# A change to a kernel

A Trainium2 kernel in raw Bass. Each change is traced through the code before it is run; then its result is given, and at the end why.

## The inputs

From the reference program:

~~~python
D_MODEL = 1024
BATCH = 1
SEQ = 512
DEPTH = 2
N_MIXERS = 2
N_POOL_LAYERS = (DEPTH + 1) // 2
N_ATTN_LAYERS = DEPTH // 2
POOL_WINDOWS = (2, 4, 8, 16)
N_POOL_GROUPS = len(POOL_WINDOWS)
POOL_GC = D_MODEL // N_POOL_GROUPS
HEAD_DIM = 64
N_HEADS = D_MODEL // HEAD_DIM
N_KV_HEADS = 4
N_GROUPS = N_HEADS // N_KV_HEADS
WINDOW = 128
BLOCK = 128
QKV_DIM = (N_HEADS + 2 * N_KV_HEADS) * HEAD_DIM
D_FF = 2816
CONV_W = 3
RMS_EPS = 1e-6
DEPTH_2 = 1
N_MIXERS_2 = 4
D_FF_2 = 4 * D_MODEL
CONV_KERNEL = 31
SHORT_CONV = 3
FOX_HEADS = 16
FOX_HEAD_DIM = D_MODEL // FOX_HEADS
Q_BLOCK = 128
GLA_HEADS = 4
GLA_DK = D_MODEL // 2
GLA_DV = D_MODEL
GLA_DK_HEAD = GLA_DK // GLA_HEADS
GLA_DV_HEAD = GLA_DV // GLA_HEADS
GLA_GATE_RANK = 16
GLA_TAU = 16.0
GLA_CHUNK = 64
_drawn_inputs = setup_inputs
def setup_inputs(seed=0):
    out = dict(first_inputs(seed))
    for name, value in second_inputs(seed + 1).items():
        if name != "x":
            out[name + "_2"] = value
    return out
def setup_inputs(seed=0):
    import zlib
    import numpy as np
    out = dict(_drawn_inputs(seed))
    spreads = {}
    factors = {'attn_b_qkv': 3.691,
     'attn_sinks': 3.156,
     'ffn_conv_b': 3.04,
     'a_b_in_2': 4.511,
     'a_ln_b_2': 5.132,
     'a_b_out_2': 3.093}
    for name, (base, spread) in spreads.items():
        noise = np.random.default_rng([zlib.crc32(name.encode()), seed]).standard_normal(out[name].shape)
        drawn = base * np.exp(spread * noise) if base else spread * noise
        out[name] = jnp.asarray(drawn.astype(out[name].dtype))
    for name, factor in factors.items():
        out[name] = (out[name] * factor).astype(out[name].dtype)
    return out
~~~

## The kernel

This version passes the check below. Parts that the changes do not touch are left out, as marked.

~~~python
from contextlib import ExitStack
import numpy as np
import concourse.bass as bass
from concourse import mybir
F32 = mybir.dt.float32
F32R = mybir.dt.float32r
ALU = mybir.AluOpType
ACT = mybir.ActivationFunctionType
AX_X = mybir.AxisListType.X
P = 128
D = 1024
T = 512
C = D // P
NBLK = T // P
EPS = 1e-6
WINDOWS = (2, 4, 8, 16)
PAD = max(WINDOWS)
HEADS, KV, HD = 16, 4, 64
REP = HEADS // KV
FF_PAIRS = 2816 // P
# ... lines 21 to 27 stand in the diff
SLOTS = 4
AHEAD = 3
KT = 8
MASKED = -1.0e30
OVERLAY = 17584
MIX_STEPS = 16
VEC_PARTS = [("pool_b", C), ("pool_scale", C), ("g_mix0", C), ("g_mix1", C), ("g_ffn0", C), ("g_ffn1", C),
             ("g_final", C), ("g_mix2", C), ("g_mlp2", C), ("b_qkv", 12), ("b_in", 2 * C), ("conv_b", C),
             ("ln_g", C), ("ln_b", C), ("b_out", C), ("sinks", HEADS), ("glu", 2 * FF_PAIRS * 8),
             ("conv_w", C * TAPS)]
VEC = {}
_at = 0
for _name, _n in VEC_PARTS:
    VEC[_name] = _at
    _at += _n
VEC_COLS = _at
CST_DIST, CST_INV, CST_ID = 0, 2 * P, 2 * P + PAD
CST_COLS = CST_ID + P
SLOPE = [float(np.float32(2.0 ** (-8.0 / HEADS * (h + 1)))) for h in range(HEADS)]
QKV_ORDER = (8, 10, 0, 1, 2, 3, 9, 11, 4, 5, 6, 7)
FIRST_UNITS = 6
STEPS = [(pr, n, ih) for pr in range(2) for n in range(NBLK) for ih in range(2)]
QKV_SLOT_TILES, WO_SLOT_TILES = 7, 8
WO_SLOT = 7
WO_HALVES = [(kh, th, c) for kh in range(2) for th in range(2) for c in range(C)]
SPLIT_SLOT = {0: (9,), 1: (10,), 2: (11,), 4: (12,), 5: (13,), 6: (14,), 7: (15,), 12: (16,), 13: (17,), 14: (18,), 15: (19,)}
QKV_EVICT_SLOT = {1: 6, 3: 8}
QKV_EVICT_EARLY = {3: 7, 5: 9, 6: 10, 7: 11}
QKV_OUT_SLOT = {2: 6, 3: 7, 4: 8, 5: 9, 6: 10, 7: 11}
V1_SLOT = 4
HALF_SLOT = 16
class Phase:
    def __init__(self, name, weights, units, tiles, unit, chain):
        self.name, self.weights, self.units, self.tiles = name, weights, units, tiles
        self.unit, self.chain = unit, chain
        self.end_chain = chain + (2 * units if name == "pool" else units)
def plan(w):
    phases, unit, chain = {}, 0, 0
# ... lines 66 to 103 left out
    if peel_last:
        step(n - 1)
def build(nc, xT, vec_in, cst_in, w_in, out):
    ph, UNITS, CHAINS = plan(w_in)
    order = list(ph.values())
    with ExitStack() as ctx:
        def sb(name, shape, dt=F32, scope=ctx):
            return scope.enter_context(nc.sbuf_tensor(name, shape, dt))
        def sem(name):
            return ctx.enter_context(nc.semaphore(name))
        whi = sb("whi", [P, SLOTS, KT * P], F32R)
        wlo = sb("wlo", [P, SLOTS, KT * P], F32R)
        xh = sb("xh", [P, C, T], F32R)
        xl = sb("xl", [P, C, T], F32R)
        with ExitStack() as own:
            ahi = sb("ahi", [P, 2, 8, T], F32R, own)
            alo = sb("alo", [P, 2, 8, T], F32R, own)
        with ExitStack() as own:
            zT = sb("zT", [P, 4, NBLK, 2 * P], F32, own)
            wg = sb("wg", [P, 4, 2, 2 * P], F32, own)
            near = sb("near", [P, 5, PAD + P + PAD], F32, own)
            mix = sb("mix", [P, 2, 4, P + PAD], F32, own)
            mixed = sb("mixed", [P, NBLK, 4, P + PAD], F32, own)
            pick = sb("pick", [P, NBLK, NBLK], F32, own)
            rms4 = sb("rms4", [P, NBLK], F32, own)
            rinv4 = sb("rinv4", [P, NBLK], F32, own)
        with ExitStack() as own:
            ohi = sb("ohi", [P, C, T], F32R, own)
        with ExitStack() as own:
            qkvT = sb("qkvT", [P, 12, T], F32, own)
            olo = sb("olo", [P, C, T], F32R, own)
            vt = sb("vt", [P, NBLK, 2, P], F32, own)
            prob = sb("prob", [P, 3, REP, 2 * P], F32, own)
            pT = sb("pT", [P, 2, 2, REP * P], F32, own)
            stat = sb("stat", [P, 6, NBLK * KV, REP], F32, own)
        with ExitStack() as own:
            ylo = sb("ylo", [P, C, T], F32R, own)
            yhi = sb("yhi", [P, C, T], F32R, own)
# ... lines 142 to 153 stand in the diff
        raw = sb("raw", [P, SLOTS, KT * P])
        vec = sb("vec", [P, VEC_COLS])
        cst = sb("cst", [P, CST_COLS])
        ones = sb("ones", [P, P])
        eps = sb("eps", [P, 5])
        gfm = sb("gfm", [P, C])
        pbs = sb("pbs", [P, C])
        q_scale = sb("q_scale", [P, C])
        r1 = sb("r1", [P, T])
        rms = sb("rms", [P, T])
        rinv = sb("rinv", [P, T])
        ssum = sb("ssum", [P, 2, T])
        sq = sb("sq", [P, 2, T])
        u = sb("u", [P, 4, 2 + T])
        tmp = sb("tmp", [P, 4, T])
        gate = sb("gate", [P, 2, T])
        prod = sb("prod", [P, 2, T])
        bank = [ctx.enter_context(nc.psum_tensor(f"bank{b}", [P, T], F32)) for b in range(8)]
        acc = bank[0:4]
        norm = bank[4:6]
        taps = bank[5]
        x_in = [sem(f"x_in{q}") for q in range(4)]
        head_loaded = sem("head_loaded")
        vec_loaded = sem("vec_loaded")
        cst_loaded = sem("cst_loaded")
        w_loaded = [sem(f"w_loaded{s}") for s in range(SLOTS)]
        hi_done = sem("hi_done")
        lo_done = sem("lo_done")
        chain_done = sem("chain_done")
        acc_free = sem("acc_free")
        setup = sem("setup")
        xh_ready = sem("xh_ready")
        xl_ready = sem("xl_ready")
        sq_ready = sem("sq_ready")
        squared = sem("squared")
        pair_summed = sem("pair_summed")
        ssum_ready = sem("ssum_ready")
        norm_done = sem("norm_done")
        rms_ready = sem("rms_ready")
        rinv_ready = sem("rinv_ready")
        near_steps = sem("near_steps")
        mix_steps = sem("mix_steps")
        mixed_act = sem("mixed_act")
        mixed_dve = sem("mixed_dve")
        mean_ready = sem("mean_ready")
        res_biased = sem("res_biased")
        pooled = sem("pooled")
        tap2_done = sem("tap2_done")
        tap1_done = sem("tap1_done")
        tap0_done = sem("tap0_done")
        gate_ready = sem("gate_ready")
        prod_ready = sem("prod_ready")
        act_hi = sem("act_hi")
        act_lo = sem("act_lo")
        qkv_ready = sem("qkv_ready")
        vT_done = sem("vT_done")
        v_ready = sem("v_ready")
        scores_done = sem("scores_done")
        wo_done = sem("wo_done")
        wo_free = sem("wo_free")
        q_scales = sem("q_scales")
        biased = sem("biased")
        max_steps = sem("max_steps")
        exp_done = sem("exp_done")
        den_steps = sem("den_steps")
        pT_done = sem("pT_done")
        pT_ready = sem("pT_ready")
        pv_done = sem("pv_done")
        p_scaled = sem("p_scaled")
        o_hi = sem("o_hi")
        o_lo = sem("o_lo")
# ... lines 225 to 233 stand in the diff
        tapped_steps = sem("tapped_steps")
        tap_steps = sem("tap_steps")
        late_steps = sem("late_steps")
        hv_ready = sem("hv_ready")
        mean_done = sem("mean_done")
        xc_ready = sem("xc_ready")
        xcsq_ready = sem("xcsq_ready")
        early_pair = sem("early_pair")
        late_sums = sem("late_sums")
        sqsum_done = sem("sqsum_done")
        ln_scaled = sem("ln_scaled")
        ln_silu = sem("ln_silu")
        ln_hi = sem("ln_hi")
        ln_lo = sem("ln_lo")
        stored = sem("stored")
        ident = cst[:, CST_ID:CST_ID + P]
        def v(name, e=0):
            return col(vec, VEC[name] + e)
        qb, qs = pbs, q_scale
        dist = cst[:, CST_DIST:CST_DIST + 2 * P]
        def o_at(t, s):
            pr, n, ih = STEPS[s]
            return t[:, 4 * pr:4 * pr + 4, n * P:(n + 1) * P].rearrange("p (h i) q -> p h i q", h=2)[:, :, ih, :]
        def wo_unit_end(j):
            return WO_HALVES[j][1] == 1 and WO_HALVES[j][2] % 2 == 1
        def wo_ends(j):
            return sum(wo_unit_end(i) for i in range(j + 1))
        def wait_wo_evicted(eng, j):
            if wo_unit_end(j):
                eng.wait_ge(acc_free, ph["wo"].chain + wo_ends(j))
            else:
                eng.wait_ge(wo_free, j + 1 - wo_ends(j))
        def square_of(c):
            return sq[:, c] if c < 2 else tmp[:, c - 2] if c < 6 else gate[:, c - 6]
        on = slice(PAD, PAD + P + PAD)
        NORMS = ["pool", "ffn0", "qkv", "ffn1", "ain", "mlp"]
        GAIN = {"pool": "g_mix0", "ffn0": "g_ffn0", "qkv": "g_mix1", "ffn1": "g_ffn1", "mlp": "g_mlp2"}
# ... lines 271 to 291 left out
        def _(sp):
# ... lines 293 to 322 left out
            last = ph["mlp_down3"]
            for c in range(C):
                sp.wait_ge(acc_free, last.chain + c + 1)
# ... lines 326 to 328 left out
        def _(pool):
            pool.wait_ge(setup, 1)
            pool.wait_ge(cst_loaded, 16)
            nc.gpsimd.tensor_copy(near[:, 0, PAD:PAD + P], ident).then_inc(near_steps, 1)
# ... lines 333 to 361 left out
            for c in range(C):
                if c >= 2:
                    pool.wait_ge(hv_ready, c - 1)
                for k in range(1, POOL_TAPS[c]):
                    a = tapped[:, made % PARTS, :] if k == 1 else prod[:, c % 2, :]
# ... lines 367 to 369 left out
                    nc.gpsimd.tensor_tensor(prod[:, c % 2, :], a, tapped[:, (made + k) % PARTS, :], ALU.add)\
# ... lines 371 to 377 left out
        def _(pe):
            def three(out_, hi, lo, mh, ml, first, last):
                nc.tensor.matmul(out_, hi, mh, start=first, stop=False)
                nc.tensor.matmul(out_, hi, ml, start=False, stop=False)
                return nc.tensor.matmul(out_, lo, mh, start=False, stop=last)
            def chain(p, i, k, hi, lo):
# ... lines 384 to 386 left out
                for t in range(p.tiles):
                    w = slice(t * P, (t + 1) * P)
                    mm = three(acc[k][:], whi[:, k, w], wlo[:, k, w], hi[:, t, :], lo[:, t, :],
                               t == 0, t == p.tiles - 1)
                mm.then_inc(chain_done, 1)
            def first_chains(name, norm_name, n=2):
# ... lines 393 to 395 left out
                for t in range(C):
# ... lines 397 to 402 left out
                    for k in range(n):
                        mm = three(acc[k][:], whi[:, k, w], wlo[:, k, w], xh[:, t, :], xl[:, t, :],
                                   t == 0, t == C - 1)
                        if t == C - 1:
                            mm.then_inc(chain_done, 1)
# ... lines 408 to 436 left out
            def project_pooled(g):
                pe.wait_ge(x_in[g], 16)
                pe.wait_ge(lo_done, g + 1)
                for h in range(2):
# ... lines 441 to 443 left out
                    for e in range(2):
                        b = 2 * h + e
                        for t in range(2):
                            mm = nc.tensor.matmul(acc[n % 4][:, e * 2 * P:(e + 1) * 2 * P],
                                                  res[:, 2 * g + t, b * P:(b + 1) * P], wg[:, g, t, :],
                                                  start=(t == 0), stop=(t == 1))
                    mm.then_inc(chain_done, 1)
            def token_sums(g):
                pe.wait_ge(pair_summed, g + 1)
                for b in range(NBLK):
                    mm = nc.tensor.matmul(norm[0][:, 0:NBLK], square_of(2 * g)[:, b * P:(b + 1) * P], pick[:, b, :],
                                          start=(g == 0 and b == 0), stop=(g == 3 and b == NBLK - 1))
                if g == 3:
                    mm.then_inc(sqsum_done, 1)
            def window_mean(c):
# ... lines 459 to 463 left out
                for b in range(NBLK):
                    w = slice(o * P, (o + 1) * P)
                    mm = nc.tensor.matmul(bank[4 + c % 4][:, b * P:(b + 1) * P], zT[:, g, b, w],
                                          mixed[:, b, g, 0:P], start=True, stop=(b == 0))
                    if b:
                        mm = nc.tensor.matmul(bank[4 + c % 4][:, b * P:b * P + WINDOWS[g]], zT[:, g, b - 1, w],
                                              mixed[:, b - 1, g, P:P + WINDOWS[g]], start=False, stop=True)
                mm.then_inc(mean_ready, 1)
# ... lines 472 to 489 left out
            def scores(s):
# ... lines 491 to 495 left out
                for i in range(2):
                    for half in range(2):
                        rows = slice(HD * half, HD * (half + 1))
                        mm = nc.tensor.matmul(acc[2 + half][:, i * 2 * P + k0:(i + 1) * 2 * P],
# ... lines 500 to 502 left out
                mm.then_inc(scores_done, 1)
            def transposes(s):
# ... lines 505 to 508 left out
                for b in range(keys(n) // P, 2):
                    for j in range(REP):
                        mm = nc.tensor.transpose(bank[4 + b][:, j * P:(j + 1) * P],
                                                 prob[:, s % 3, j, b * P:(b + 1) * P], ident)
                mm.then_inc(pT_done, 1)
            def values(s):
# ... lines 515 to 520 left out
                for half in range(2):
                    for b in range(b0, 2):
                        for i in range(2):
                            j = 2 * half + i
                            mm = nc.tensor.matmul(bank[6][HD * i:HD * (i + 1), half * P:(half + 1) * P],
                                                  vt[:, n - 1 + b, pr, HD * half:HD * (half + 1)],
                                                  pT[:, s % 2, b, j * P:(j + 1) * P], start=(b == b0), stop=(b == 1))
                mm.then_inc(pv_done, 1)
            def value_transposes(pr):
# ... lines 530 to 532 left out
                for n in range(NBLK):
                    mm = nc.tensor.transpose(bank[7][:, n * P:(n + 1) * P],
                                             qkvT[:, 10 + pr, n * P:(n + 1) * P], ident)
                mm.then_inc(vT_done, 1)
            def qkv_tile(x):
# ... lines 538 to 542 left out
                mm = three(acc[u % 2][:], whi[:, k, w], wlo[:, k, w], xh[:, t, :], xl[:, t, :], t == 0, t == C - 1)
                if t == C - 1:
                    mm.then_inc(chain_done, 1)
            def wo_tile(x):
# ... lines 547 to 561 left out
                        wait_wo_evicted(pe, j - 4 if last_pass and c >= 4 else j - 2)
                mm = three(at[:, 0:2 * P], whi[:, k, w], wlo[:, k, w], ohi[:, 4 * kh + t, tok_],
                           olo[:, 4 * kh + t, tok_], t == 0, t == 3)
                if t == 3:
                    mm.then_inc(chain_done if wo_unit_end(j) else wo_done, 1)
            qkv_left, wo_left = iter(range(8 * (12 - FIRST_UNITS))), iter(range(4 * len(WO_HALVES)))
            def dense(s):
                if s < WO_SLOT:
                    for _, x in zip(range(QKV_SLOT_TILES), qkv_left):
                        qkv_tile(x)
                else:
                    for _ in range(WO_SLOT_TILES):
                        wo_tile(next(wo_left))
            last = len(STEPS) - 1
            first_chains("qkv", "qkv")
            chain(p, 0, 2, xh, xl)
            chain(p, 0, 3, xh, xl)
            pe.wait_ge(cst_loaded, 16)
            value_transposes(0)
            chain(p, 1, 0, xh, xl)
            chain(p, 1, 1, xh, xl)
            for s in range(last + 4):
                if s == 0:
                    dense(s)
                if s <= last:
                    scores(s)
                if 0 <= s - 2 <= last:
                    transposes(s - 2)
                if s == V1_SLOT:
                    value_transposes(1)
                if s >= 3:
                    values(s - 3)
                if s:
                    dense(s)
            for x in wo_left:
                wo_tile(x)
            wait_wo_evicted(pe, len(WO_HALVES) - 3)
            feed_forward("ffn1", FF_PARTS)
# ... lines 600 to 613 stand in the diff
                    pe.wait_ge(rms_ready, RR["ain"] + 2)
                pe.wait_ge(hv_ready, c + 1)
                mm = nc.tensor.matmul(norm[0][:], ones[:], hv[:, c, :], start=(c == 0), stop=(c == C - 1))
                if c == C - 1:
                    mm.then_inc(mean_done, 1)
            for c in range(C):
                if c == 0:
                    first_chains("ain", "ain")
                for k in (2 * (c % 2), 2 * (c % 2) + 1) if c else ():
                    chain(p, c // 2, k, xh, xl)
                if c >= 1:
                    convolve(c - 1)
                if c >= 2:
                    feature_sum(c - 2)
            convolve(C - 1)
            feature_sum(C - 2)
            feature_sum(C - 1)
            for sem_, count, c in ((xcsq_ready, 1, 0), (xcsq_ready, 2, 1), (early_pair, 1, 2), (late_sums, 3, 4)):
                pe.wait_ge(sem_, count)
                mm = nc.tensor.matmul(norm[1][:], ones[:], square_of(c), start=(c == 0), stop=(c == 4))
            mm.then_inc(sqsum_done, 1)
            p = ph["aout"]
            pe.wait_ge(lo_done, p.unit + 2)
            pe.wait_ge(acc_free, p.chain - 2)
            for t in range(C):
                pe.wait_ge(ln_lo, t + 1)
                w = slice(t * P, (t + 1) * P)
                for k in range(2):
                    mm = three(acc[k][:], whi[:, k, w], wlo[:, k, w], yhi[:, t, :], ylo[:, t, :],
                               t == 0, t == C - 1)
                    if t == C - 1:
                        mm.then_inc(chain_done, 1)
            for k in range(2, p.units):
                chain(p, k // SLOTS, k % SLOTS, yhi, ylo)
            feed_forward("mlp", MLP_PARTS)
        @block.scalar
        def _(act):
            def split_hi(base, i, k, tiles=KT):
# ... lines 652 to 657 left out
                nc.scalar.activation(whi[:, s, 0:tiles * P], raw[:, s, 0:tiles * P], ACT.Copy)\
                    .then_inc(hi_done, 1)
            def prepare(name, c, buf, reads_done):
# ... lines 661 to 668 left out
                nc.scalar.activation(row(xh, c), row(res, c), ACT.Copy, scale=gain).then_inc(xh_ready, 1)
                if name == "ain":
                    nc.scalar.activation(sq[:, 0, :], row(res, c), ACT.Square).then_inc(sq_ready, 1)
                    nc.scalar.activation(sq[:, 1, :], row(res, c), ACT.Square, scale=v("g_final", c))\
# ... lines 673 to 675 left out
            def root(name, which=0):
                act.wait_ge(norm_done, ND[name] + 1)
                nc.scalar.activation(rms[:], norm[which][:], ACT.Sqrt, scale=1.0 / D, bias=eps[:, 0:1])\
# ... lines 679 to 691 left out
            def ffn_up(name, layer, buf, first, buffer_free):
                p = ph[name]
                pair_base, act_base, q0 = pair0[name], act0[name], pair0[name] % FF_PAIRS
                def step(i):
                    for b in range(2):
                        pair = pair_base + 2 * i + b
                        for j in range(2):
# ... lines 699 to 702 left out
                            par = VEC["glu"] + ((layer * FF_PAIRS + q0) * 2 + k) * 4 + 16 * i
                            act.wait_ge(acc_free, p.chain + SLOTS * i + k + 1)
                            act.wait_ge(vec_loaded, 16)
                            nc.scalar.activation(tmp[:, k, :], u[:, k, 2:2 + T], ACT.Identity,
                                                 scale=col(vec, par + 2), bias=col(vec, par + 3))\
# ... lines 708 to 713 left out
                        nc.scalar.activation(row(ahi[:, buf], 2 * i + b), prod[:, b, :], ACT.Copy)\
                            .then_inc(act_hi, 1)
                run(act, step, p.units // SLOTS, peel_first=bool(first))
            def mlp_up(name, buf, first, buffer_free):
                p, act_base = ph[name], act0[name]
                def step(i):
                    for k in range(SLOTS):
# ... lines 721 to 725 left out
                        nc.scalar.activation(row(ahi[:, buf], SLOTS * i + k), tmp[:, k, :], ACT.Copy)\
# ... lines 727 to 743 left out
            head = VEC["glu"]
            act.dma_start(vec[:, 0:head], vec_in[:, 0:head]).then_inc(head_loaded, 16)
# ... lines 746 to 749 left out
            act.dma_start(vec[:, head:], vec_in[:, head:]).then_inc(vec_loaded, 16)
# ... lines 751 to 758 left out
            def weigh_pooled(g):
                act.wait_ge(w_loaded[g], 16)
                nc.scalar.activation(wg[:, g, 0, :].rearrange("p (o n) -> p o n", o=2),
                                     raw[:, g, 0:4 * P].rearrange("p (o t n) -> p o t n", o=2, t=2)[:, :, 0, :],
                                     ACT.Copy, scale=v("g_mix0", 2 * g)).then_inc(hi_done, 1)
# ... lines 764 to 767 left out
            def weigh_mixed(b):
                nc.scalar.activation(mixed[:, b], mix[:, 1 if b == 0 else 0], ACT.Copy, scale=rinv4[:, b:b + 1])\
# ... lines 770 to 778 left out
            nc.scalar.activation(rms4[:], norm[0][:, 0:NBLK], ACT.Sqrt, scale=1.0 / D, bias=eps[:, 0:1])\
# ... lines 780 to 796 left out
            def qkv_out(u):
                m = QKV_ORDER[u]
                act.wait_ge(acc_free, p.chain + u + 1)
                if m < C:
                    act.wait_ge(q_scales, 2)
                    nc.scalar.activation(row(qkvT, m), tmp[:, u % SLOTS, :], ACT.Identity, bias=qb[:, m:m + 1],
                                         scale=qs[:, m:m + 1]).then_inc(qkv_ready, 1)
# ... lines 804 to 806 left out
            def copy_v(pr):
                act.wait_ge(vT_done, pr + 1)
                nc.scalar.activation(vt[:, :, pr, :], bank[7][:].rearrange("p (n d) -> p n d", n=NBLK),
                                     ACT.Copy).then_inc(v_ready, 1)
# ... lines 811 to 818 left out
            def copy_pT(s):
# ... lines 820 to 823 left out
                for b in range(b0, 2):
                    last = nc.scalar.activation(pT[:, s % 2, b, :], bank[4 + b][:], ACT.Copy)
                last.then_inc(pT_ready, 1)
            def out_hi(s):
                act.wait_ge(pv_done, s + 1)
                nc.scalar.activation(o_at(ohi, s), bank[6][:, 0:2 * P].rearrange("p (j q) -> p j q", j=2), ACT.Copy)\
                    .then_inc(o_hi, 1)
            def prepare_half(m):
                th, c = divmod(m, C)
                at = slice(th * 2 * P, (th + 1) * 2 * P)
                wait_wo_evicted(act, len(WO_HALVES) - 2 * C + m)
                act.wait_ge(ssum_ready, SS["ffn1"] + m)
                act.wait_ge(chain_done, ph["qkv"].end_chain)
                nc.scalar.activation(xh[:, c, at], res[:, c, at], ACT.Copy, scale=v("g_ffn1", c)).then_inc(xh_ready, 1)
                nc.scalar.activation(sq[:, m % 2, at], res[:, c, at], ACT.Square).then_inc(sq_ready, 1)
            last = len(STEPS) - 1
            act.wait_ge(vec_loaded, 16)
            act.wait_ge(cst_loaded, 16)
            for m in range(FIRST_UNITS):
                split_hi(p.unit, 0, m + AHEAD)
                if m == 0:
                    root("qkv")
                qkv_out(m)
                if m == 3:
                    copy_v(0)
            for s in range(last + 4):
                if s in QKV_OUT_SLOT:
                    qkv_out(QKV_OUT_SLOT[s])
                if 0 <= s - 2 <= last:
                    copy_pT(s - 2)
                if s == V1_SLOT:
                    copy_v(1)
                if s >= 3:
                    out_hi(s - 3)
                for m in SPLIT_SLOT.get(s, ()):
                    split_hi(p.unit, 0, m)
                if s <= last:
                    exps(s)
                if s >= HALF_SLOT:
                    prepare_half(2 * (s - HALF_SLOT))
                    prepare_half(2 * (s - HALF_SLOT) + 1)
            for m in range(2 * (last + 4 - HALF_SLOT), 2 * C):
                if m in (C + 1, C + 3, C + 5):
# ... lines 867 to 884 stand in the diff
                    n = sum(POOL_TAPS[:c]) + k
                    if n >= PARTS:
                        m = n - PARTS
                        cm = next(j for j in range(C) if m < sum(POOL_TAPS[:j + 1]))
                        act.wait_ge(tapped_steps, sum(POOL_TAPS[:cm]) - cm + max(m - sum(POOL_TAPS[:cm]), 1))
                    tap = PE_TAPS[c] + k
                    nc.scalar.activation(tapped[:, n % PARTS, :], hc[:, c % 2, tap:tap + T], ACT.Identity,
                                         scale=v("conv_w", c * TAPS + tap),
                                         bias=v("conv_b", c) if k == 0 else 0.0).then_inc(tapped_ready, 1)
            nc.scalar.activation(eps[:, 3:4], eps[:, 0:1], ACT.Sqrt)
            for c in range(C):
                if c < C - 1:
                    split_hi(p.unit, 0, 2 * c + AHEAD)
                if c == 0:
                    act.wait_ge(rinv_ready, 6)
                    nc.scalar.activation(rms[:], rinv[:], ACT.Sqrt, scale=1.0 / D, bias=eps[:, 1:2])\
# ... lines 901 to 907 stand in the diff
                                     bias=v("b_in", C + c)).then_inc(sig_ready, 1)
                if c < C - 1:
                    split_hi(p.unit, 0, 2 * c + 1 + AHEAD)
# ... lines 911 to 919 stand in the diff
                if c + 1 < C:
                    diagonals(c + 1)
                else:
                    split_hi(p.unit, 0, 2 * c + AHEAD)
                    split_hi(p.unit, 0, 2 * c + 1 + AHEAD)
            products(C - 1, range(PARTS, POOL_TAPS[C - 1]))
            nc.scalar.activation(eps[:, 4:5], eps[:, 0:1], ACT.Sqrt)
            for c in range(C):
                act.wait_ge(xc_ready, c + 1)
                nc.scalar.activation(square_of(c), hv[:, c, :], ACT.Square).then_inc(xcsq_ready, 1)
            act.wait_ge(sqsum_done, 2)
            nc.scalar.activation(rms[:], norm[1][:], ACT.Sqrt, scale=1.0 / D, bias=eps[:, 0:1]).then_inc(rms_ready, 1)
            for c in range(C):
                act.wait_ge(ln_scaled, c + 1)
                nc.scalar.activation(hv[:, c, :], hv[:, c, :], ACT.Silu, scale=v("ln_g", c), bias=v("ln_b", c))\
                    .then_inc(ln_silu, 1)
                act.wait_ge(ln_silu, c + 1)
                nc.scalar.activation(yhi[:, c, :], hv[:, c, :], ACT.Copy).then_inc(ln_hi, 1)
            finish("aout", "mlp", ph["ain"].end_chain)
            feed_forward("mlp", MLP_PARTS, None, None)
        @block.vector
        def _(dve):
            V = nc.vector
            def split_lo(base, i, k, tiles=KT):
                if isinstance(i, int) and base + SLOTS * i + k >= UNITS:
                    return
                s = k % SLOTS
                dve.wait_ge(hi_done, base + SLOTS * i + k + 1)
                V.tensor_tensor(wlo[:, s, 0:tiles * P], raw[:, s, 0:tiles * P],
                                whi[:, s, 0:tiles * P].bitcast(F32), ALU.subtract).then_inc(lo_done, 1)
            def prepare(name, c):
                gain = col(gfm, c) if name == "ain" else v(GAIN[name], c)
                dve.wait_ge(xh_ready, X[name] + c + 1)
                V.scalar_tensor_tensor(row(xl, c), row(res, c), gain, row(xh, c).bitcast(F32),
                                       op0=ALU.mult, op1=ALU.subtract).then_inc(xl_ready, 1)
            def invert(name, k0):
                dve.wait_ge(rms_ready, RR[name] + 1)
# ... lines 957 to 988 left out
            def ffn_up(name, layer, buf, first, rinv_count):
                p = ph[name]
                pair_base, act_base, q0 = pair0[name], act0[name], pair0[name] % FF_PAIRS
                def step(i):
                    for b in range(2):
                        pair = pair_base + 2 * i + b
                        par = VEC["glu"] + ((layer * FF_PAIRS + q0) * 2 + 2 * b) * 4 + 16 * i
# ... lines 996 to 1002 left out
                        for shift, done, before in ((1, tap1_done, tap2_done), (0, tap0_done, tap1_done)):
                            for j in range(2):
                                k = 2 * b + j
                                dve.wait_ge(before, 2 * pair + j + 1)
                                V.scalar_tensor_tensor(tmp[:, k, :], u[:, k, shift:shift + T],
                                                       col(vec, par + 4 * j + shift), tmp[:, k, :],
# ... lines 1009 to 1014 left out
                        V.tensor_tensor(row(alo[:, buf], 2 * i + b), prod[:, b, :],
                                        row(ahi[:, buf], 2 * i + b).bitcast(F32), ALU.subtract)\
                            .then_inc(act_lo, 1)
                run(dve, step, p.units // SLOTS, peel_first=bool(first))
            def mlp_up(name, buf, first, rinv_count):
                p, act_base = ph[name], act0[name]
                def step(i):
                    for k in range(SLOTS):
# ... lines 1023 to 1032 left out
                        V.tensor_tensor(row(alo[:, buf], SLOTS * i + k), tmp[:, k, :],
                                        row(ahi[:, buf], SLOTS * i + k).bitcast(F32), ALU.subtract)\
# ... lines 1035 to 1067 left out
            V.tensor_tensor(pbs[:], vec[:, VEC["pool_b"]:VEC["pool_b"] + C],
                            vec[:, VEC["pool_scale"]:VEC["pool_scale"] + C], ALU.mult)
            V.tensor_tensor(gfm[:], vec[:, VEC["g_final"]:VEC["g_final"] + C],
                            vec[:, VEC["g_mix2"]:VEC["g_mix2"] + C], ALU.mult).then_inc(setup, 1)
# ... lines 1072 to 1085 left out
            def window_weights():
                dve.wait_ge(near_steps, 6)
                for g, win in enumerate(WINDOWS):
                    V.scalar_tensor_tensor(mix[:, 0, g, :], near[:, g + 1, on], 1.0 / win, near[:, 0, on],
                                           op0=ALU.mult, op1=ALU.subtract).then_inc(mix_steps, 1)
# ... lines 1091 to 1095 left out
                for g, win in enumerate(WINDOWS):
                    e = win - 1
                    V.tensor_copy(mix[:, 1, g, e:], mix[:, 0, g, e:]).then_inc(mix_steps, 1)
                    V.tensor_tensor(mix[:, 1, g, 0:e], mix[:, 1, g, 0:e], near[:, 0, PAD:PAD + e], ALU.subtract)\
# ... lines 1100 to 1102 left out
            def add_pooled(c):
                dve.wait_ge(mean_ready, c + 1)
                dve.wait_ge(res_biased, c + 1)
                V.scalar_tensor_tensor(res[:, c, :], bank[4 + c % 4][:], v("pool_scale", c), res[:, c, :],
# ... lines 1107 to 1146 left out
            def front(s):
# ... lines 1148 to 1152 left out
                for half in range(2):
                    for i in range(2):
                        j, h = 2 * half + i, 8 * pr + REP * half + 2 * ih + i
                        V.tensor_tensor_reduce(out=prob[:, s % 3, j, k0:2 * P],
                                               in0=acc[2 + half][:, i * 2 * P + k0:(i + 1) * 2 * P],
                                               in1=dist[:, k0:2 * P], scale=SLOPE[h], scalar=v("sinks", h),
# ... lines 1159 to 1161 left out
                at = VEC["sinks"] + 8 * pr
                sinks = vec[:, at:at + 8].rearrange("p (h i) -> p h i", h=2)[:, :, 2 * ih:2 * ih + 2]
                V.tensor_scalar(stat[:, 1, s, :], stat[:, 0, s, :], -1.0, None, ALU.mult).then_inc(max_steps, 1)
                V.tensor_tensor(stat[:, 2, s, :].rearrange("p (h i) -> p h i", h=2), sinks,
                                stat[:, 0, s, :].rearrange("p (h i) -> p h i", h=2), ALU.subtract).then_inc(max_steps, 1)
# ... lines 1167 to 1171 left out
            def out_lo(s):
                dve.wait_ge(o_hi, s + 1)
                V.tensor_tensor(o_at(olo, s), bank[6][:, 0:2 * P].rearrange("p (j q) -> p j q", j=2),
                                o_at(ohi, s).bitcast(F32), ALU.subtract).then_inc(o_lo, 1)
            def prepare_half(m):
# ... lines 1177 to 1179 left out
                V.scalar_tensor_tensor(xl[:, c, at], res[:, c, at], v("g_ffn1", c), xh[:, c, at].bitcast(F32),
                                       op0=ALU.mult, op1=ALU.subtract).then_inc(xl_ready, 1)
# ... lines 1182 to 1191 left out
            last = len(STEPS) - 1
            dve.wait_ge(vec_loaded, 16)
            dve.wait_ge(cst_loaded, 16)
            dve.wait_ge(q_scales, 1)
            V.tensor_tensor(qb[:], vec[:, VEC["b_qkv"]:VEC["b_qkv"] + C], qs[:], ALU.mult)\
                .then_inc(q_scales, 1)
            for m in range(FIRST_UNITS):
                split_lo(p.unit, 0, m + AHEAD)
                if m == 0:
                    invert("qkv", 3)
                qkv_evict(m)
            for s in range(last + 4):
                if s in QKV_EVICT_EARLY:
                    qkv_evict(QKV_EVICT_EARLY[s])
                if s > WO_SLOT:
                    wo_add(2 * (s - 1 - WO_SLOT) + 1)
                if 0 <= s - 1 <= last:
                    denominators(s - 1)
                if s <= last:
                    front(s)
                if s >= 3:
                    out_lo(s - 3)
                if s in QKV_EVICT_SLOT:
                    qkv_evict(QKV_EVICT_SLOT[s])
                for m in SPLIT_SLOT.get(s, ()):
                    split_lo(p.unit, 0, m)
                if s >= WO_SLOT:
                    wo_add(2 * (s - WO_SLOT))
                if s >= HALF_SLOT:
                    prepare_half(2 * (s - HALF_SLOT))
                    prepare_half(2 * (s - HALF_SLOT) + 1)
            wo_add(2 * (last + 3 - WO_SLOT) + 1)
            for m in range(2 * (last + 4 - HALF_SLOT), 2 * C):
                if m >= C:
                    wo_add(len(WO_HALVES) - 2 * C + m)
                    if m in (C + 1, C + 3, C + 5):
                        split_lo(wo.unit, 0, C + (m - C) // 2)
# ... lines 1229 to 1237 stand in the diff
                return range(PE_TAPS[c] + POOL_TAPS[c], TAPS - LATE_TAPS[c])
            def late_taps(c):
                return range(TAPS - LATE_TAPS[c], TAPS)
            def own_tap(c, n, k):
                x, w = hc[:, c % 2, k:k + T], v("conv_w", c * TAPS + k)
                if n == 0:
                    V.tensor_scalar(taps[:], x, w, None, ALU.mult).then_inc(tap_steps, 1)
                    return
                dve.wait_ge(tap_steps, sum(len(own_taps(j)) for j in range(c)) + n)
                V.scalar_tensor_tensor(hv[:, c, :] if n == len(own_taps(c)) - 1 else taps[:], x, w, taps[:],
                                       op0=ALU.mult, op1=ALU.add).then_inc(tap_steps, 1)
            def late_tap(c, n, k):
                x, w, at = hc[:, c % 2, k:k + T], v("conv_w", c * TAPS + k), bank[6 + c % 2][:]
                if n == 0:
                    dve.wait_ge(conv_done, c + 1)
                else:
                    dve.wait_ge(late_steps, sum(LATE_TAPS[:c]) + c + n)
                V.scalar_tensor_tensor(at, x, w, at, op0=ALU.mult, op1=ALU.add).then_inc(late_steps, 1)
            def collect(c):
                dve.wait_ge(tapped_steps, sum(POOL_TAPS[:c + 1]) - c - 1)
                dve.wait_ge(tap_steps, sum(len(own_taps(j)) for j in range(c + 1)))
                V.tensor_tensor(hv[:, c, :], prod[:, c % 2, :], hv[:, c, :], ALU.add).then_inc(late_steps, 1)
                dve.wait_ge(late_steps, sum(LATE_TAPS[:c + 1]) + c + 1)
                dve.wait_ge(conv_done, c + 1)
                V.tensor_tensor(hv[:, c, :], bank[6 + c % 2][:], hv[:, c, :], ALU.add).then_inc(hv_ready, 1)
            for c in range(C):
                b = c % 2
                if c == 0:
                    split_lo(p.unit, 0, AHEAD)
                    dve.wait_ge(norm_done, ND["ain"] + 2)
                    V.tensor_scalar(rinv[:], norm[0][:], EPS, None, ALU.mult).then_inc(rinv_ready, 1)
                    dve.wait_ge(rinv_ready, 5)
                    V.tensor_tensor(rinv[:], norm[1][:], rinv[:], ALU.add).then_inc(rinv_ready, 1)
                    V.memset(ssum[:], 0.0).then_inc(ssum_ready, 1)
                    dve.wait_ge(rms_ready, RR["ain"] + 1)
                    V.reciprocal(rinv[:], rms[:]).then_inc(rinv_ready, 1)
                    dve.wait_ge(rinv_ready, 7)
                for j in range(2):
                    k = 2 * b + j
                    dve.wait_ge(chain_done, p.chain + 2 * c + j + 1)
                    V.tensor_tensor(tmp[:, k, :], acc[k][:], rinv[:], ALU.mult).then_inc(acc_free, 1)
                if 0 < c < C - 1:
                    split_lo(p.unit, 0, 2 * c + AHEAD)
# ... lines 1281 to 1286 stand in the diff
                own, late = own_taps(c), late_taps(c - 1) if c else []
                for n in range(max(len(own), len(late) + LATE_START)):
                    if n < len(own):
# ... lines 1290 to 1299 stand in the diff
                    collect(c - 1)
            collect(C - 1)
            split_lo(p.unit, 0, 2 * C - 2 + AHEAD)
            dve.wait_ge(mean_done, 1)
            for c in range(C):
                V.scalar_tensor_tensor(hv[:, c, :], norm[0][:], -1.0 / D, hv[:, c, :],
                                       op0=ALU.mult, op1=ALU.add).then_inc(xc_ready, 1)
            for n, (c, e) in enumerate(((4, 5), (6, 7), (4, 6))):
                dve.wait_ge(xcsq_ready, 6 if n == 0 else C)
                if n == 2:
                    dve.wait_ge(late_sums, 2)
                V.tensor_tensor(square_of(c), square_of(c), square_of(e), ALU.add).then_inc(late_sums, 1)
            split_lo(p.unit, 0, 2 * C - 1 + AHEAD)
            dve.wait_ge(rms_ready, RR["mlp"])
            V.reciprocal(rinv[:], rms[:]).then_inc(rinv_ready, 1)
            dve.wait_ge(rinv_ready, 8)
            for c in range(C):
                V.tensor_tensor(hv[:, c, :], hv[:, c, :], rinv[:], ALU.mult).then_inc(ln_scaled, 1)
                if c >= 2:
                    dve.wait_ge(ln_hi, c - 1)
                    V.tensor_tensor(ylo[:, c - 2, :], hv[:, c - 2, :], yhi[:, c - 2, :].bitcast(F32),
                                    ALU.subtract).then_inc(ln_lo, 1)
            for c in (C - 2, C - 1):
                dve.wait_ge(ln_hi, c + 1)
                V.tensor_tensor(ylo[:, c, :], hv[:, c, :], yhi[:, c, :].bitcast(F32), ALU.subtract)\
                    .then_inc(ln_lo, 1)
            V.reciprocal(r1[:], r1[:]).then_inc(rinv_ready, 1)
            dve.wait_ge(rinv_ready, 9)
            finish("aout", "mlp", out_bias="b_out")
            feed_forward("mlp", MLP_PARTS, None, None, 10)
def _units(w):
    k, n = w.shape
    return np.ascontiguousarray(w.reshape(k // P, P, n // P, P).transpose(2, 1, 0, 3).reshape(n // P, P, k))
def _cols(v_):
    return v_.reshape(-1, P).T
def kernel(**inputs):
    import concourse.bacc as _bacc
    from concourse.bass_utils import run_bass_kernel_spmd as _run
# ... lines 1338 to 1365 left out
    parts = {
# ... lines 1367 to 1373 left out
        "conv_w": a["a_conv_w_2"][0].reshape(TAPS, C, P).transpose(2, 1, 0).reshape(P, -1),
    }
    vec = np.ascontiguousarray(np.concatenate([parts[name] for name, _ in VEC_PARTS], axis=1))
# ... lines 1377 to 1380 left out
    arrays = {"xT": np.ascontiguousarray(a["x"][0].T.reshape(C, P, T).transpose(1, 0, 2)), "vec_in": vec, "cst_in": cst}
# ... lines 1382 to 1389 left out
~~~

## The check

Each version is built for the chip and then run in the instruction-level simulator with its race detector on. The run must end, and the outputs must be finite and agree with the reference within bounds. A version can fail by a data race, a semaphore race, a deadlock, NaN or inf, wrong values, a read of memory that it has not written, or a refusal by the build. The simulator fills memory that was never written with NaN and refuses most reads of bytes that still belong to an earlier tile.

## Change 1, to the kernel above

~~~diff
--- before.py
+++ after.py
@@ -21,7 +21,8 @@
 FF_PARTS = (8, 8, 6)
 MLP_PARTS = (8, 8, 8, 8)
 TAPS = 31
-PE_TAPS = (9, 8, 7, 7, 7, 7, 12, 13)
+PE_TAPS = (8, 7, 6, 6, 6, 6, 11, 12)
+DIAGS = 3
 POOL_TAPS = (11, 11, 11, 11, 11, 11, 10, 5)
 LATE_TAPS = (4, 5, 6, 6, 6, 6, 1, 0)
 PARTS = 6
@@ -142,12 +143,8 @@
         with ExitStack() as own:
             hv = sb("hv", [P, C, T], F32, own)
             hc = sb("hc", [P, 2, TAPS - 1 + T], F32, own)
-            hch = sb("hch", [P, 2, TAPS - 1 + T], F32R, own)
-            hcl = sb("hcl", [P, 2, TAPS - 1 + T], F32R, own)
-            dgh = sb("dgh", [P, 2, max(PE_TAPS) * P], F32R, own)
-            dgl = sb("dgl", [P, 2, max(PE_TAPS) * P], F32R, own)
-            cwh = sb("cwh", [P, C * TAPS], F32R, own)
-            cwl = sb("cwl", [P, C * TAPS], F32, own)
+            sb("beside", [P, OVERLAY - C * T - 2 * (TAPS - 1 + T) - DIAGS * max(PE_TAPS) * P - PARTS * T], F32, own)
+            dg = sb("dg", [P, DIAGS, max(PE_TAPS) * P], F32, own)
             tapped = sb("tapped", [P, PARTS, T], F32, own)
         sb("overlay", [P, OVERLAY])
         res = sb("res", [P, C, T])
@@ -225,9 +222,6 @@
         x2_ready = sem("x2_ready")
         sig_ready = sem("sig_ready")
         hc_ready = sem("hc_ready")
-        hch_ready = sem("hch_ready")
-        hcl_ready = sem("hcl_ready")
-        taps_split = sem("taps_split")
         diag_ready = sem("diag_ready")
         conv_done = sem("conv_done")
         tapped_ready = sem("tapped_ready")
@@ -600,14 +594,14 @@
             p = ph["ain"]
             def convolve(c):
                 b = c % 2
-                pe.wait_ge(hcl_ready, c + 1)
+                pe.wait_ge(hc_ready, c + 2)
                 pe.wait_ge(diag_ready, c + 1)
                 if c >= 2:
                     pe.wait_ge(hv_ready, c - 1)
                 for k in range(PE_TAPS[c]):
                     w = slice(k * P, (k + 1) * P)
-                    mm = three(bank[6 + b][:], dgh[:, b, w], dgl[:, b, w], hch[:, b, k:k + T],
-                               hcl[:, b, k:k + T], k == 0, k == PE_TAPS[c] - 1)
+                    mm = nc.tensor.matmul(bank[6 + b][:], dg[:, c % DIAGS, w], hc[:, b, k:k + T],
+                                          start=(k == 0), stop=(k == PE_TAPS[c] - 1))
                 mm.then_inc(conv_done, 1)
             def feature_sum(c):
                 if c == 0:
@@ -867,18 +861,13 @@
                     split_hi(wo.unit, 0, C + (m - C) // 2)
                 prepare_half(m)
             feed_forward("ffn1", FF_PARTS, 1, "ain")
-            nc.scalar.activation(cwh[:], vec[:, VEC["conv_w"]:VEC["conv_w"] + C * TAPS], ACT.Copy)\
-                .then_inc(taps_split, 1)
             p = ph["ain"]
             def diagonals(c):
-                if c >= 2:
-                    act.wait_ge(conv_done, c - 1)
+                if c >= DIAGS:
+                    act.wait_ge(conv_done, c - DIAGS + 1)
                 for k in range(PE_TAPS[c]):
-                    e = c * TAPS + k
-                    nc.scalar.activation(dgh[:, c % 2, k * P:(k + 1) * P], ident, ACT.Copy,
-                                         scale=cwh[:, e:e + 1].bitcast(F32))
-                    last = nc.scalar.activation(dgl[:, c % 2, k * P:(k + 1) * P], ident, ACT.Copy,
-                                                scale=cwl[:, e:e + 1])
+                    last = nc.scalar.activation(dg[:, c % DIAGS, k * P:(k + 1) * P], ident, ACT.Copy,
+                                                scale=v("conv_w", c * TAPS + k))
                 last.then_inc(diag_ready, 1)
             def products(c, ks):
                 for k in ks:
@@ -901,7 +890,6 @@
                         .then_inc(rms_ready, 1)
                     nc.scalar.activation(r1[:], norm[0][:], ACT.Sqrt, scale=1.0 / D, bias=eps[:, 0:1])\
                         .then_inc(rms_ready, 1)
-                    act.wait_ge(taps_split, 2)
                     diagonals(0)
                 act.wait_ge(acc_free, p.chain + 2 * c + 2)
                 nc.scalar.activation(gate[:, c % 2, :], tmp[:, 2 * (c % 2) + 1, :], ACT.Sigmoid,
@@ -911,9 +899,6 @@
                 if 1 <= c < C - 1:
                     products(c - 1, range(PARTS, POOL_TAPS[c - 1]))
                 act.wait_ge(hc_ready, c + 2)
-                if c >= 2:
-                    act.wait_ge(conv_done, c - 1)
-                nc.scalar.activation(hch[:, c % 2, :], hc[:, c % 2, :], ACT.Copy).then_inc(hch_ready, 1)
                 if c == C - 1:
                     products(c - 1, range(PARTS, POOL_TAPS[c - 1]))
                 products(c, range(min(PARTS, POOL_TAPS[c])))
@@ -1229,9 +1214,6 @@
                 prepare_half(m)
             feed_forward("ffn1", FF_PARTS, 1, "ain", 4)
             p = ph["ain"]
-            dve.wait_ge(taps_split, 1)
-            V.tensor_tensor(cwl[:], vec[:, VEC["conv_w"]:VEC["conv_w"] + C * TAPS], cwh[:].bitcast(F32),
-                            ALU.subtract).then_inc(taps_split, 1)
             V.memset(hc[:, :, 0:TAPS - 1], 0.0).then_inc(hc_ready, 1)
             LATE_START = 2
             def own_taps(c):
@@ -1281,6 +1263,7 @@
                 dve.wait_ge(sig_ready, c + 1)
                 if c >= 2:
                     dve.wait_ge(tapped_ready, sum(POOL_TAPS[:c - 1]))
+                    dve.wait_ge(conv_done, c - 1)
                 V.scalar_tensor_tensor(hc[:, b, TAPS - 1:TAPS - 1 + T], tmp[:, 2 * b, :], v("b_in", c),
                                        gate[:, b, :], op0=ALU.add, op1=ALU.mult).then_inc(hc_ready, 1)
                 dve.wait_ge(hc_ready, c + 2)
@@ -1290,10 +1273,6 @@
                         own_tap(c, n, own[n])
                     if n == 2 and c < C - 1:
                         split_lo(p.unit, 0, 2 * c + 1 + AHEAD)
-                    if n == (4 if 0 < c < C - 1 else 0):
-                        dve.wait_ge(hch_ready, c + 1)
-                        V.tensor_tensor(hcl[:, b, :], hc[:, b, :], hch[:, b, :].bitcast(F32), ALU.subtract)\
-                            .then_inc(hcl_ready, 1)
                     if 0 <= n - LATE_START < len(late):
                         late_tap(c - 1, n - LATE_START, late[n - LATE_START])
                 if c:
~~~

### Trace

1. The hunks in order.
- Constants: each `PE_TAPS` entry drops by one; `DIAGS = 3`.
- Overlay scope: `hch`, `hcl`, `dgh`, `dgl`, `cwh`, `cwl` go. A filler `beside` and `dg` [P, 3, 1536] F32 come between `hc` and `tapped`.
- Semaphores `hch_ready`, `hcl_ready`, `taps_split` go.
- PE `convolve`: waits on `hc_ready` c+2; one F32 matmul per tap from `dg[:, c % 3]` and `hc[:, b]` into `bank[6 + b]`.
- ACT: the `cwh` copy goes; `diagonals` is gated by `conv_done` c-2 from c=3 and scaled by `v("conv_w", ...)`. The `taps_split` wait and the `hch` copy with its `conv_done` wait go.
- DVE: the `cwl` subtract and its wait go; the `hc` write gains `conv_done` c-1; the `hcl` subtract goes.

2. Tap cover. At c=0 PE takes 0..7, ACT products 8..18, `own_taps` 19..26, late 27..30. At c=3 PE takes 0..5, products 6..16, own 17..24, late 25..30. At c=7 PE takes 0..11, products 12..16, own 17..30, late none. All 31 taps appear once. `own_tap` still ends in `hv`, and the count `len(own_taps(j))` follows the new lengths.

3. `hc` is now read by PE; can DVE overwrite it too early? At c=2 DVE writes slot 0 after `conv_done` 1, which is convolve(0). At c=5 it needs 4, convolve(3), also slot 1. At c=7 it needs 6, convolve(5). ACT readers are covered by `tapped_ready` at `sum(POOL_TAPS[:c - 1])`. In the other direction PE's c+2 counts the memset plus writes 0..c, all from DVE. Both directions are ordered.

4. Can that new wait close a cycle? DVE at c=5 waits for convolve(3), which PE issues in its trip 4. It needs `hc_ready` 5 (DVE trip 3), `diag_ready` 4 (ACT trip 2) and `hv_ready` 2 (collect(1), DVE trip 2). The chains before it use units 8 and 9. DVE split unit 8 in trip 2 (2*2+1+3) and unit 9 in trip 3 (2*3+3). Every requirement lies in an earlier trip, so there is no cycle.

5. `dg` slots. `diagonals(3)` runs in ACT trip 2, writes slot 0 and waits for `conv_done` 1, convolve(0), the slot's last reader. `diagonals(5)` writes slot 2 after `conv_done` 3. `diagonals(7)` writes slot 1 after `conv_done` 5, convolve(4). PE waits on `diag_ready` c+1. The slot reuse holds.

6. Operands. `dg` and `hc` are both F32, as are `zT` and `mixed` in `window_mean`. An offset of k elements in `hc` is a multiple of 4 bytes. The output is 512 fp32 columns, one PSUM bank as the Trainium skill's PSUM page allows, with `start` only at k=0. `conv_w` lies in `vec[:, head:]`, and ACT waited for `vec_loaded` 16 before the attention loop.

7. Removed waits. `diagonals(0)` writes over `alo` bytes. It follows `act.wait_ge(rinv_ready, 6)`, which DVE raises after `norm_done` ND["ain"]+2, hence after PE's down chains. The DVE `tmp` write in trip c follows its own `sig_ready` waits. `gate` reuse at c follows ACT's `hc_ready` wait in trip c-1. Bank 6+b still waits on `hv_ready` c-1, and late taps wait on `conv_done`. None of these needed the removed semaphores.

8. The space inside the overlay. In floats the new scope is `hv` 4096, `hc` 2*542 = 1084, `dg` 3*12*128 = 4608, `tapped` 6*512 = 3072, and `beside` = 17584-4096-1084-4608-3072 = 4724. The sum is exactly 17584, 70336 bytes, with no spare byte. Does the allocator place tensors without gaps? `hc` is 4336 bytes and `beside` 18896; both are multiples of 16 but not of 32.

9. The old scope tests that question. Its raw sum is 4096 + 3*1084 + 2*3328 + 2*248 + 3072 = 17572 floats, 70288 bytes, yet `OVERLAY` is 17584, 48 bytes more. With starts rounded up to 32 bytes: `hv` ends at 16384; `hc` ends at 20720, so `hch` starts at 20736; it ends at 25072, so `hcl` starts at 25088 and ends at 29424; `dgh` starts at 29440 and ends at 42752; `dgl` ends at 56064; `cwh` ends at 57056; `cwl` ends at 58048; `tapped` ends at 70336. That is 17584*4 exactly. Rounding to 64 would add 32 bytes at each of `cwh` and `cwl` and miss. The other scopes are smaller: the `qkvT` scope sums to 6144+4096+1024+3072+2048+384 = 16768 floats, and `ahi`/`alo` take 16384. So the constant was set by this scope under 32-byte rounding. The Trainium skill does not say how raw allocations are rounded; the match is the evidence.

10. The new scope under the same rounding: `hv` to 16384; `hc` to 20720; `beside` from 20736 to 39632; `dg` from 39648 to 58080; `tapped` from 58080 to 70368. That is 32 bytes past 70336. `sb("overlay", [P, OVERLAY])` reserves only 70336 bytes, and the next allocation is `res`. The last 8 floats of `tapped[:, 5, :]` therefore lie on `res[:, 0, 0:8]`.

11. Is `res` live then? ACT writes slot 5 at n=5, in trip 0 of the `ain` loop, and again whenever n % 6 is 5. Channel tile 0 of `res`, tokens 0..7, holds the residual that `finish("aout", ...)` should add to. The xh/xl preparation of `ain` read it before `norm_done`. The body of `finish` is left out, but the residual stream must pass through it. These bytes then hold a finite tap product. Nothing rewrites them in the printed lines.

12. Would a race show first? The `ain` readers of `res` are ordered before ACT's write by `rinv_ready` 6. DVE's later update of `res` follows the pool reads through `tapped_steps` and `collect`. The accesses are ordered, so the damage is silent, and the values are finite. The scopes already share addresses, so the builder is not expected to object.

13. Weighing: semaphores, slots, taps and operands all hold. The fault is the filler that ignores rounding of `hc` and itself and pushes `tapped` 32 bytes into `res`. It is certain if starts are rounded to 32 bytes, which the old constant matches to the byte. 128 features of 8 tokens would lose their residual and, through the norm and MLP, spoil those tokens. The forecast is wrong values; if allocation were gapless, the version would pass.

Verdict before the run: it gives wrong values (chance of passing: 32 in 100).

### Result

The version read memory that it had not written, or went out of bounds.

~~~text
RuntimeError: Attempt to read data for sbuf tensor res (id: 35) accessed memory that's potentially conflicting with
  - tapped (line 112, 
~~~

## Trying a fix

Step 10 found this fault: the message's `res` and `tapped` are the pair whose bytes it shows sharing 32 bytes past `OVERLAY`. The message is cut after `line 112`, so it confirms the pair, not the byte count. The filler's width must shrink by 8 floats to absorb the rounding.

~~~diff
--- before.py
+++ after.py
@@ -144,5 +144,5 @@
             hv = sb("hv", [P, C, T], F32, own)
             hc = sb("hc", [P, 2, TAPS - 1 + T], F32, own)
-            sb("beside", [P, OVERLAY - C * T - 2 * (TAPS - 1 + T) - DIAGS * max(PE_TAPS) * P - PARTS * T], F32, own)
+            sb("beside", [P, OVERLAY - C * T - 2 * (TAPS - 1 + T) - DIAGS * max(PE_TAPS) * P - PARTS * T - 8], F32, own)
             dg = sb("dg", [P, DIAGS, max(PE_TAPS) * P], F32, own)
             tapped = sb("tapped", [P, PARTS, T], F32, own)
~~~

With 4716 floats, `beside` runs from 20736 to 39600, `dg` from 39616 to 58048 and `tapped` from 58048 to 70336, exactly the overlay. Rounding starts to 64 bytes gives the same places. No semaphore or operand changes. The remaining risk is a second fault behind the first, such as an ordering the removed waits supplied in left-out lines; steps 3 to 7 hold for the printed ones, so a pass is likely. Chance of passing: 88 in 100.

The patched version passed the check.

The pass confirms that a narrower filler ends the overlap and that no second fault hid behind it; it does not measure the rounding, and the patched version was not run on a chip. The patch cures the fault and gives up nothing of the change. The cause's "must shrink by 8 floats" is too strong: by the same 32-byte rounding 4 suffice. Deleting `beside` would also end the overlap, but it moves `dg` and `tapped` onto other shared bytes.

## Why change 1 failed

The deciding rule comes from the code's layout and the message: every tensor of a scope must end inside `OVERLAY` after its start is rounded, and most reads of bytes that another tensor holds are refused. Before the change the constant fitted its largest scope with that rounding counted. A chip would be harmed too (not run): tap products would replace the residual of channel tile 0, tokens 0 to 7.

The trace in hindsight. Steps 8 to 11 found the overlap, and their sums hold on recount; the refused read and the patched version's pass agree with them. Step 12 went wrong at "the damage is silent". Its "the builder is not expected to object" held, since the refusal came from the simulator's run. It tested for a race and for an objection at build time, and never for the simulator's own refusal, though the check says it "refuses most reads of bytes that still belong to an earlier tile". That case is met before any output is compared. Its remark that scopes already share addresses says nothing about that read check: those scopes are meant to share, while `res` is allocated after `overlay` and stays live. Step 13 carried the error into "The forecast is wrong values". It also left room for a pass through gapless allocation, although step 9's match to the byte had spoken against that.

To carry over. When a filler sizes a hand-made overlay scope to the exact limit, add the start rounding of every tensor in it. If a tensor that spills onto a live neighbour is written there, expect the simulator to refuse a later read of those bytes through the neighbour, before any output is compared.
